# A change to a kernel

A Trainium2 kernel in Tile. Each change is traced through the code before it is run; then its result is given, and at the end why.

## The inputs

From the reference program:

~~~python
D_MODEL = 1024
BATCH = 1
SEQ = 256
DEPTH = 2
GRID_W = 64
CTX_LEN = 256
N_BRANCH = 3
BRANCH_W = 512
POOL_WINDOWS = (2, 4, 8, 16)
POOL_GROUPS = 4
POOL_GW = BRANCH_W // POOL_GROUPS
RWKV_HEADS = 8
RWKV_HD = BRANCH_W // RWKV_HEADS
DECAY_LORA = 32
ICLR_LORA = 32
GATE_LORA = 96
GN_EPS = 64e-5
NAT_HEADS = 8
NAT_HD = BRANCH_W // NAT_HEADS
NAT_KH_MAX = 8
NAT_KW = 16
NAT_SCALE = NAT_HD ** -0.5
D_FF = 2816
N_EXPERTS = 8
TOP_K = 2
N_DENSE = (DEPTH + 1) // 2
N_MOE = DEPTH // 2
RMS_EPS = 1e-6
IN_RWKV = 3 * BRANCH_W + 2 * DECAY_LORA + 2 * ICLR_LORA + GATE_LORA
OFF_RWKV = BRANCH_W
OFF_Q = OFF_RWKV + IN_RWKV
OFF_K = OFF_Q + BRANCH_W
OFF_V = OFF_K + BRANCH_W
OFF_GATE = OFF_V + BRANCH_W
IN_TOTAL = OFF_GATE + N_BRANCH * D_MODEL
kernel_name = 'hybrid_pool_rwkv7_nat_moe_dit'
~~~

The reference program's inputs, by name, type and shape:

~~~text
x: float32 [1, 256, 1024]
c: float32 [1, 1024]
ctx: float32 [1, 256, 1024]
c_ctx: float32 [1024]
w_mod: float32 [2, 1024, 6144]
b_mod: float32 [2, 6144]
norm_mix_g: float32 [2, 1024]
norm_ffn_g: float32 [2, 1024]
w_in: float32 [2, 1024, 6880]
pool_w: float32 [2, 4, 128, 128]
pool_scale: float32 [2, 512]
shift_mu: float32 [2, 2, 1760]
decay_w0: float32 [2, 2, 512]
decay_w2: float32 [2, 2, 32, 512]
iclr_a0: float32 [2, 2, 512]
iclr_a2: float32 [2, 2, 32, 512]
key_kk: float32 [2, 512]
key_ka: float32 [2, 512]
bonus_rk: float32 [2, 8, 64]
gn_g: float32 [2, 512]
gn_b: float32 [2, 512]
gate_g2: float32 [2, 96, 512]
nat_qn_g: float32 [2, 64]
nat_kn_g: float32 [2, 64]
nat_rpb: float32 [2, 8, 15, 31]
w_branch: float32 [2, 3, 512, 1024]
w_out: float32 [2, 1024, 1024]
ffn_w1: float32 [1, 1024, 2816]
ffn_w3: float32 [1, 1024, 2816]
ffn_w2: float32 [1, 2816, 1024]
router: float32 [1, 1024, 8]
moe_w1: float32 [1, 8, 1024, 2816]
moe_w3: float32 [1, 8, 1024, 2816]
moe_w2: float32 [1, 8, 2816, 1024]
~~~

## The kernel

This version passes the check below. Parts that the changes do not touch are left out, as marked.

~~~python
import math
from contextlib import ExitStack
import numpy as np
import concourse.bass as bass
import concourse.tile as tile
from concourse import mybir
from concourse._compat import with_exitstack
F32 = mybir.dt.float32
F32R = mybir.dt.float32r
I32 = mybir.dt.int32
AF = mybir.ActivationFunctionType
OP = mybir.AluOpType
AX = mybir.AxisListType
PSUM = bass.MemoryType.PSUM
DRAM = bass.MemoryType.DRAM
D = 1024
KD = 8
# ... lines 18 to 20 left out
KF = 22
NE = 8
FCH = [(0, 512), (512, 512), (1024, 512), (1536, 512), (2048, 512), (2560, 256)]
DECAY_C = math.exp(-0.5)
NEG = -1.0e30
V_PSC, V_MUP, V_MUN, V_W0, V_A0, V_KKK, V_KKA, V_BON, V_GNG, V_GNB, V_QN, V_KN, V_BMOD, V_NG = (
    0, 4, 18, 32, 40, 48, 52, 56, 60, 64, 68, 69, 70, 118)
V_N = 134
T_LO, T_GLO, T_K, T_R, T_V, T_Q, T_AK, T_AV, T_ZP, T_ZG = 0, 1, 2, 6, 10, 14, 18, 22, 26, 30
N_IN = 54
C_ID, C_MSK, C_I2, C_OB, C_ON, C_SEL, C_HC = 0, 128, 256, 320, 448, 576, 578
# ... lines 32 to 46 stand in the diff
        self.dbg = dbg or {}
        self.nlo = 0
        self.raw_bufs = None
        self.cpool = ctx.enter_context(tc.tile_pool(name="consts", bufs=1))
        self.dram = ctx.enter_context(tc.tile_pool(name="dr", bufs=1, space=DRAM))
        nc = self.nc
        cst = self.cpool.tile([128, C_N], F32, name="cst")
        nc.sync.dma_start(cst, I["cst"])
        self.cst = cst
        self.ident = cst[:, C_ID:C_ID + 128]
        self.mask = cst[:, C_MSK:C_MSK + 128]
        self.i2 = cst[:, C_I2:C_I2 + 64]
        self.ob = cst[:, C_OB:C_OB + 128]
        self.ones = cst[:, C_ON:C_ON + 128]
        hb = self.cpool.tile([8, 4, 128], F32R, name="hb")
        with tc.tile_pool(name="hb0", bufs=1) as hp:
            hb0 = hp.tile([8, 4, 128], F32, name="hb0")
            nc.sync.dma_start(hb0, I["heads"])
            nc.vector.tensor_copy(hb, hb0)
        self.hb = hb
        self.vec = []
        for l in range(2):
            v = self.cpool.tile([128, V_N], F32, name=f"vec{l}")
# ... lines 70 to 75 stand in the diff
    def psum(self, name, **banks):
        self.banks = banks
        self.ps = self.tc.tile_pool(name=f"ps{name}", bufs=1, space=PSUM, reuse_waits="tile")
        return self.ps
    def bank(self, tag, n):
        t = self.psp.tile([128, 512], F32, name=tag, tag=tag, bufs=self.banks[tag])
        return t[:, :n]
    def mm(self, n=512):
        return self.bank("mm", n)
    def sm(self, n=512):
        return self.bank("sm", n)
    def ch(self, n=512):
        return self.bank("ch", n)
    def u(self, n=512, dt=F32):
        t = (self.up if n == 512 else self.vp).tile([128, n], dt, name="u", tag=f"u{n}")
# ... lines 91 to 97 left out
    def split(self, hi, lo, src, hi_eng="act", lo_eng="dve"):
        nc = self.nc
        if hi_eng == "act":
            nc.scalar.copy(hi, src)
# ... lines 102 to 105 left out
    def wload(self, src, n, lo_eng=None, hi_eng="act"):
        raw = self.wp.tile([128, self.wn], F32, name="wraw", tag="wraw", bufs=self.raw_bufs)
        self.nc.sync.dma_start(raw[:, :n], src)
        hi = self.wp.tile([128, self.wn], F32R, name="whi", tag="whi")
        lo = self.wp.tile([128, self.wn], F32R, name="wlo", tag="wlo")
        if lo_eng is None:
# ... lines 112 to 115 left out
    def mm3(self, ps, parts):
        nc = self.nc
        n = len(parts)
        for i, (wh, wl, xh, xl) in enumerate(parts):
# ... lines 120 to 122 left out
    def rsqrt(self, src, n, scale, eps, floor=None):
        nc = self.nc
        x, y, t = (self.tiny.tile([128, n], F32, name="rs", tag="rs") for _ in range(3))
        if floor is None:
            nc.vector.tensor_scalar(x, src, scale, eps, op0=OP.mult, op1=OP.add)
# ... lines 128 to 130 left out
        nc.vector.tensor_scalar(y.bitcast(I32), t.bitcast(I32), -1.0, float(0x5F3759DF), op0=OP.mult, op1=OP.add)
        for _ in range(3):
            nc.vector.scalar_tensor_tensor(t, y, -0.5, y, op0=OP.mult, op1=OP.mult)
            nc.vector.tensor_tensor(t, t, x, op=OP.mult)
            nc.vector.scalar_tensor_tensor(y, t, 1.5, y, op0=OP.add, op1=OP.mult)
        return y
    def head_rsqrt(self, sq, n, scale, eps, floor=None):
        nc = self.nc
        nt = n // 128
        ss = self.sm(8 * nt)
        for c in range(4):
            for t in range(nt):
                nc.tensor.matmul(ss[:, 8 * t + 2 * c:8 * t + 2 * c + 2], sq[c][:, 128 * t:128 * t + 128],
                                 self.cst[:, C_HC:C_HC + 2], start=True, stop=True)
        y = self.rsqrt(ss, 8 * nt, scale, eps, floor)
        tp = self.sm(n)
        for t in range(nt):
            nc.tensor.transpose(tp[0:8, 128 * t:128 * t + 128], y[:, 8 * t:8 * t + 8], self.ident)
        hi, lo = (self.tiny.tile([8, 512], F32R, name="rh", tag="rh", bufs=4)[:, :n] for _ in range(2))
        self.split(hi, lo, tp[0:8, :], "act", "dve")
        return hi, lo
    def head_rows(self, rs, c, n):
        ps = self.sm(n)
# ... lines 154 to 166 left out
    def mod_part(self, l, j):
        nc = self.nc
        m = self.cpool.tile([128, KD, 2], F32, name=f"mod{l}_{j}")
        b = self.vec[l][:, V_BMOD + 8 * j:V_BMOD + 8 * j + 8]
        for half in range(2):
            ch = 2 * j + half
            ps = self.mm()
            for q in range(4):
                w = self.wp.tile([128, 2, 512], F32, name="wraw", tag="wraw", bufs=self.raw_bufs)
                nc.sync.dma_start(w, self.I["w_mod"][l, ch, :, 1024 * q:1024 * q + 1024])
                for kk in range(2):
                    g = 2 * (q % 2) + kk
                    nc.tensor.matmul(ps[32 * g:32 * g + 32, :], self.cs[:, 2 * q + kk, :], w[:, kk, :],
                                     start=q < 2, stop=q >= 2, tile_position=(0, 32 * g))
            row = self.scr()
            nc.scalar.copy(row, ps)
            pt = self.sm(8)
# ... lines 184 to 187 left out
            nc.vector.tensor_tensor(m[:, f0:f0 + 4], pt.rearrange("p (k i) -> p k i", i=2),
                                    b[:, f0:f0 + 4].unsqueeze(2).to_broadcast([128, 4, 2]), op=OP.add)
            yield 6.0
        if j in (1, 4):
            g = self.vec[l][:, V_NG + 8 * (j // 3):V_NG + 8 * (j // 3) + 8]
            nc.vector.tensor_scalar(m, m, 1.0, None, op0=OP.add)
            nc.vector.tensor_tensor(m, m, g.unsqueeze(2).to_broadcast([128, KD, 2]), op=OP.mult)
# ... lines 195 to 197 left out
    def norm_mod(self, x, l, which, lo, n, alloc, keep=False):
        nc = self.nc
        nt = n // 128
        ss = self.sm(KD * nt)
        for k in range(KD):
            sq = self.scr(n)
            nc.scalar.activation(sq, x[k], AF.Square)
            for t in range(nt):
                nc.tensor.matmul(ss[:, KD * t + k:KD * t + k + 1], sq[:, 128 * t:128 * t + 128], self.ones[:, 0:1],
                                 start=True, stop=True)
        s1 = self.tiny.tile([128, nt], F32, name="rs", tag="rs")
        nc.vector.tensor_reduce(s1, ss.rearrange("p (t k) -> p t k", k=KD), axis=AX.X, op=OP.add)
        r1 = self.rsqrt(s1, nt, 1.0 / D, 1e-6)
        dg = self.scr(n)
        rs = self.sm(n)
        for t in range(nt):
            s = slice(128 * t, 128 * t + 128)
# ... lines 215 to 217 left out
        res, full = [], []
        for k in range(KD):
            t = alloc(n, F32) if keep else self.scr(n)
            nc.vector.tensor_tensor(t, x[k], rs, op=OP.mult)
            for c0 in range(lo, lo + n, 256):
                i = 0 if c0 >= 256 else 1
                s = slice(c0 - lo, c0 - lo + 256)
                nc.vector.tensor_scalar(t[:, s], t[:, s], A[:, k, i:i + 1], B[:, k, i:i + 1],
                                        op0=OP.mult, op1=OP.add)
# ... lines 227 to 229 left out
            res.append((hi, lw))
            full.append(t)
        return (res, full) if keep else res
    def scr(self, n=512, dt=F32):
        t = self.sp.tile([128, n], dt, name="scr", tag="scr")
        return t
    def in_tile(self, l, j, full):
        hi, lo = self.wload(self.I["w_in"][l, j], 1024)
        n = 512 if full else 256
        ps = self.mm(n)
        s = slice(512 - n, 512)
# ... lines 241 to 243 left out
    def shifted(self, l, j, ps, pool, out=None):
        nc = self.nc
        v = self.vec[l]
        z = out if out is not None else pool(512, F32)
        nc.scalar.activation(z, ps, AF.Copy, scale=self.mu0[:, j:j + 1])
        z2, p2 = z.rearrange("p (s t) -> p s t", s=2), ps.rearrange("p (s t) -> p s t", s=2)
        nc.vector.scalar_tensor_tensor(z2[:, :, 1:], p2[:, :, :255], v[:, V_MUP + j:V_MUP + j + 1],
                                       z2[:, :, 1:], op0=OP.mult, op1=OP.add)
        nc.vector.scalar_tensor_tensor(z2[:, :, :255], p2[:, :, 1:], v[:, V_MUN + j:V_MUN + j + 1],
                                       z2[:, :, :255], op0=OP.mult, op1=OP.add)
# ... lines 254 to 261 left out
    def rwkv_front(self, l):
        nc, I, v = self.nc, self.I, self.vec[l]
        sv = self.sp_small
        self.mu0 = sv.tile([128, 14], F32, name="mu0")
        nc.vector.tensor_tensor(self.mu0, v[:, V_MUP:V_MUP + 14], v[:, V_MUN:V_MUN + 14], op=OP.add)
        nc.vector.tensor_scalar(self.mu0, self.mu0, -1.0, 1.0, op0=OP.mult, op1=OP.add)
        kah = sv.tile([128, 4], F32, name="kah")
        nc.vector.tensor_scalar(kah, v[:, V_KKA:V_KKA + 4], 0.5, None, op0=OP.mult)
        ka1 = sv.tile([128, 4], F32, name="ka1")
        nc.vector.tensor_scalar(ka1, kah, -1.0, 1.0, op0=OP.mult, op1=OP.add)
        hwa = sv.tile([128, 16], F32, name="hwa")
        nc.vector.tensor_scalar(hwa, v[:, V_W0:V_W0 + 16], 0.5, None, op0=OP.mult)
        lw = self.stp.tile([128, 512], F32, name="lw", bufs=1)
        scm = self.stp.tile([128, 512], F32, name="scm", bufs=1)
        nc.sync.dma_start(scm, I["starts"])
        nc.sync.dma_start(lw, I["lora"][l])
        self.g2 = sv.tile([96, 512], F32, name="g2")
        nc.sync.dma_start(self.g2, I["gate_g2"][l])
        self.gc = [sv.tile([128, 4, 8], F32, name=f"gc{d}") for d in range(2)]
        lo = self.shifted(l, 0, self.in_tile(l, T_LO, True), self.kz)
        nc.scalar.activation(lo[0:64, :], lo[0:64, :], AF.Tanh)
        yield 6.0
        def half_tanh(c, d, i):
            e, b = 64 * i + 32 * d, 8 * i + 4 * d + c
            ps = self.ch()
            nc.tensor.matmul(ps, lw[e:e + 32, 128 * c:128 * c + 128], lo[e:e + 32, :], start=True, stop=True,
                             tile_position=(e, 0))
# ... lines 289 to 292 left out
        for c in range(4):
            kc = self.shifted(l, 2 + c, self.in_tile(l, T_K + c, True), self.kz)
            kz.append(kc)
            kk = self.kz()
            nc.scalar.activation(kk, kc, AF.Square, scale=v[:, V_KKK + c:V_KKK + c + 1])
            kn.append(kk)
            yield 6.0
# ... lines 300 to 303 left out
        for c in range(4):
# ... lines 305 to 307 left out
            yield 6.0
            vc = self.shifted(l, 10 + c, self.in_tile(l, T_V + c, True), self.scr1)
            yield 6.0
            bz = []
            for d in range(2):
                st = self.stp.tile([128, 8, 5, 64], F32, name="st", tag="st")
                sw, sa = half_tanh(c, d, 0), half_tanh(c, d, 1)
                nc.gpsimd.tensor_scalar(sw, sw, 0.5, 0.5, op0=OP.mult, op1=OP.add)
                cs = self.scr1()
                nc.vector.tensor_tensor_scan(cs, scm, sw, 0.0, op0=OP.mult, op1=OP.add)
# ... lines 318 to 323 left out
                nc.vector.tensor_scalar(kd, sa, kah[:, c:c + 1], ka1[:, c:c + 1], op0=OP.mult, op1=OP.add)
                nc.vector.tensor_tensor(self.order(kd, 0), self.order(kd, 0), self.order(kc, d), op=OP.mult)
                s4 = lambda i, p=slice(0, 128): st[p, :, i, :].rearrange("p (s n) j -> p s n j", s=2)
                o4 = lambda a: self.c4(self.order(a, d))
                n4 = lambda a: self.c4(self.order(a, 0))
                H = (slice(0, 64), slice(64, 128))
                for p, i in zip(H, (2, 3)):
                    nc.vector.tensor_tensor(s4(i, p), n4(kd)[p], n4(iG)[p], op=OP.mult)
                nc.vector.scalar_tensor_tensor(iG, sa, 1.0, iG, op0=OP.add, op1=OP.mult)
                for p, i in zip(H, (3, 2)):
                    nc.vector.scalar_tensor_tensor(s4(i, p), n4(iG)[p], -0.5, o4(kk)[p], op0=OP.mult, op1=OP.mult)
                nc.vector.tensor_tensor(st[:, :, 1, 1:].rearrange("p (s n) j -> p s n j", s=2),
                                        n4(G)[:, :, :, :63], o4(kk)[:, :, :, 1:], op=OP.mult)
                nc.gpsimd.tensor_copy(st[:, :, 1, 0].rearrange("p (s n) -> p s n", s=2), o4(kk)[:, :, :, 0])
                nc.scalar.copy(s4(4), o4(vc))
                nc.gpsimd.tensor_tensor(s4(0), n4(G), o4(rc), op=OP.mult)
                nc.gpsimd.tensor_tensor(self.order(kd, 0), self.order(kd, 0), self.order(rc, d), op=OP.mult)
                bz.append(kd)
                lp = self.ch()
                l3 = lp.rearrange("p (n j) -> p n j", j=64)
                for n in range(8):
                    for hh, b in ((0, 3), (64, 2)):
                        nc.tensor.matmul(l3[hh:hh + 64, n, :], st[hh:hh + 64, n, b, :], st[hh:hh + 64, n, 1, :],
                                         start=True, stop=True, tile_position=(hh, hh))
                ls = self.scr1()
                nc.vector.tensor_tensor(ls.rearrange("p (n j) -> p n j", j=64), l3,
# ... lines 350 to 356 stand in the diff
            nc.vector.tensor_scalar(rkb, self.ob, v[:, V_BON + c:V_BON + c + 1], None, op0=OP.mult)
            nc.vector.tensor_tensor(self.order(bz[0], 0), self.order(bz[0], 0), self.order(bz[1], 1), op=OP.add)
            bp = self.ch()
            nc.tensor.matmul(bp, rkb, bz[0], start=True, stop=True)
            nc.vector.tensor_tensor(vc, bp, vc, op=OP.mult)
            nc.sync.dma_start(self.bonus[c], vc)
            yield 2.0
        glo = self.shifted(l, 1, self.in_tile(l, T_GLO, True), self.u)
        nc.scalar.activation(glo[0:96, :], glo[0:96, :], AF.Tanh, scale=0.5)
        nc.gpsimd.tensor_scalar(glo[0:96, :], glo[0:96, :], 0.5, 0.5, op0=OP.mult, op1=OP.add)
        self.glo = glo
        yield 6.0
    def kz(self, n=512, dt=F32):
        t = self.kzp.tile([128, n], dt, name="kz", tag="kz")
        return t
    def scr1(self, n=512, dt=F32):
        t = self.s1.tile([128, n], dt, name="s1", tag="s1")
# ... lines 374 to 400 stand in the diff
        S = None
        for n in range(8):
            need_o = need_ctx or n >= 4
# ... lines 404 to 413 stand in the diff
            c0 = 0 if need_o else 64
            for hh, p, q in H:
                g = self.ch()
                for c in range(4):
                    nc.tensor.matmul(g[:, 128 * c + c0:128 * c + 128],
                                     st[p, c, 2:4, :].rearrange("p a b -> p (a b)"),
                                     st[p, c, c0 // 64:2, :].rearrange("p a b -> p (a b)"),
                                     start=True, stop=True, tile_position=(p.start, 0))
                nc.vector.tensor_tensor(G[:, hh, :, c0:], g.rearrange("p (c x) -> p c x", c=4)[:, :, c0:],
                                        self.mask[:, c0:].unsqueeze(1).to_broadcast([128, 4, 128 - c0]), op=OP.mult)
            yield 2.0
            for hh, p, q in H:
                g = self.ch()
                idt = self.ident[p, p]
                for c in range(4):
                    nc.tensor.transpose(g[:, 64 * c:64 * c + 64], st[p, c, 2:4, :].rearrange("p a b -> p (a b)"), idt)
                for c in range(4):
                    nc.tensor.matmul(g[p, 256 + 64 * c:320 + 64 * c], st[p, c, 4, :], idt, start=True, stop=True,
                                     tile_position=(p.start, p.start))
                g4 = g.rearrange("p (x c j) -> p x c j", x=2, c=4)
                nc.scalar.copy(BK[:, hh], g4[:, 0])
                nc.scalar.copy(XV[p, hh], g4[p, 1])
            yield 2.0
            yp = self.ch(256)
            for c in range(4):
                for hh, p, q in H:
                    nc.tensor.matmul(yp[q, 64 * c:64 * c + 64], G[p, hh, c, 64:], XV[p, hh, c, :],
                                     start=True, stop=S is None, tile_position=(p.start, q.start))
                    if S is not None:
                        nc.tensor.matmul(yp[q, 64 * c:64 * c + 64], st[p, c, 1, :], S[p, c, :],
                                         start=False, stop=True, tile_position=(p.start, q.start))
            Y = pl.tile([128, 4, 64], F32, name="Y", tag="Y")
            nc.vector.tensor_copy(Y, yp.rearrange("p (c j) -> p c j", c=4))
            yield 2.0
            xp = self.ch(256)
            for c in range(4):
                for hh, p, q in H:
                    nc.tensor.matmul(xp[q, 64 * c:64 * c + 64], tt[q, c, :], Y[q, c, :],
                                     start=True, stop=True, tile_position=(q.start, q.start))
            x3 = xp.rearrange("p (c j) -> p c j", c=4)
            nc.vector.tensor_copy(XV[64:128, 0], x3[64:128])
            nc.scalar.copy(XV[0:64, 1], x3[0:64])
            yield 2.0
            if n < 7:
                sp = self.ch(256)
                for c in range(4):
                    for hh, p, q in H:
                        nc.tensor.matmul(sp[p, 64 * c:64 * c + 64], BK[:, hh, c, :], XV[:, hh, c, :],
                                         start=True, stop=True, tile_position=(0, p.start))
                s3 = sp.rearrange("p (c j) -> p c j", c=4)
                nS = pl.tile([128, 4, 64], F32, name="S", tag="S")
                gb = self.gc[d][:, :, n].unsqueeze(2).to_broadcast([128, 4, 64])
                if S is None:
                    nc.vector.tensor_tensor(nS, s3, gb, op=OP.mult)
                else:
                    nc.vector.tensor_tensor(nS, s3, S, op=OP.add)
                    nc.vector.tensor_tensor(nS, nS, gb, op=OP.mult)
            if need_o:
                op = self.ch(256)
                for c in range(4):
                    for hh, p, q in H:
                        if S is not None:
                            nc.tensor.matmul(op[p, 64 * c:64 * c + 64], S[p, c, :], st[p, c, 0, :],
                                             start=True, stop=False, tile_position=(p.start, p.start))
                        nc.tensor.matmul(op[p, 64 * c:64 * c + 64], XV[:, hh, c, :], G[:, hh, c, :64],
                                         start=S is None, stop=True, tile_position=(0, p.start))
# ... lines 480 to 489 stand in the diff
        nc, v = self.nc, self.vec[l]
        s = slice(512 - n, 512)
        sqs = []
        for c in range(4):
            w = self.wkv[c]
            mu = self.sm(n)
            nc.tensor.matmul(mu, self.ob, w, start=True, stop=True)
            nc.vector.scalar_tensor_tensor(w, mu, -1.0 / 64, w, op0=OP.mult, op1=OP.add)
            sq = self.ht(n)
            nc.scalar.activation(sq, w, AF.Square)
            sqs.append(sq)
        rs = self.head_rsqrt(sqs, n, 1.0 / 64, 64e-5)
        for c in range(4):
# ... lines 503 to 506 left out
            nc.vector.scalar_tensor_tensor(w, w, v[:, V_GNB + c:V_GNB + c + 1], bo, op0=OP.add, op1=OP.add)
            gp = self.sm(n)
            nc.tensor.matmul(gp, self.g2[:, 128 * c:128 * c + 128], self.glo[0:96, s], start=True, stop=True)
            nc.vector.tensor_tensor(w, w, gp, op=OP.mult)
    def head_norm(self, l, t0, full, gain, scale, eps):
        nc = self.nc
        n = 512 if full else 256
        ts, sqs = [], []
        for c in range(4):
            ps = self.in_tile(l, t0 + c, full)
# ... lines 517 to 520 left out
            ts.append(t)
            sqs.append(sq)
            yield 6.0 * n / 512
# ... lines 524 to 526 left out
        yield 3.0
        return ts
    def attention(self, l, c, full, qs, ks):
        nc, v = self.nc, self.vec[l]
        nq = 512 if full else 256
        q, k = qs[c], ks[c]
        vz = self.scr()
        nc.scalar.copy(vz, self.in_tile(l, T_AV + c, True))
        vp = self.sm()
        for t in range(4):
            nc.tensor.transpose(vp[:, 128 * t:128 * t + 128], vz[:, 128 * t:128 * t + 128], self.ident)
        vt = self.u()
        nc.vector.tensor_copy(vt, vp)
        yield 6.0
        out = self.u(nq)
        for lat in ((0, 1) if full else (1,)):
            nk = 512 if lat else 256
# ... lines 544 to 550 stand in the diff
                    nc.tensor.matmul(sp, q[p, q0 + 128 * qt:q0 + 128 * qt + 128], k[p, :nk], start=True, stop=True,
                                     tile_position=(64 * hh, 0))
                    if lat:
                        bt = self.ap_.tile([128, 256], F32, name="bt", tag="bt")
                        nc.sync.dma_start(bt, self.I["bias"][l, 2 * c + hh, qt])
                        nc.vector.tensor_tensor(sp[:, 256:], sp[:, 256:], bt, op=OP.add)
                    mx = self.ap_.tile([128, 2], F32, name="mx", tag="mx")
                    nc.vector.tensor_reduce(mx[:, 0:1], sp, axis=AX.X, op=OP.max, negate=True)
                    pr = self.scr(nk)
# ... lines 560 to 566 stand in the diff
                    for t in range(nk // 128):
                        nc.tensor.matmul(op[p, 128 * qt:128 * qt + 128], vt[:, 128 * t + 64 * hh:128 * t + 64 * hh + 64],
                                         pt[:, t], start=t == 0, stop=t == nk // 128 - 1, tile_position=(0, 64 * hh))
                nc.vector.tensor_copy(out[p, q0:q0 + 256], op[p, :])
                yield 5.0
        self.nat[c] = out
    def pool_branch(self, l, full):
        nc, v = self.nc, self.vec[l]
        n = 512 if full else 256
# ... lines 576 to 578 left out
        for g in range(4):
            ps = self.in_tile(l, T_ZP + g, full)
            win = 2 << g
            h = win // 2
            iv = self.pb.tile([128, 256], F32, name="iv", tag="iv", bufs=1)
            nc.sync.dma_start(iv, self.I["pinv"][g])
            t = self.scr(n)
            for i in range(ns):
                z = self.pb.tile([128, 272], F32, name="z", tag="z")
                nc.gpsimd.memset(z[:, 0:8], 0.0)
                nc.gpsimd.memset(z[:, 264:272], 0.0)
                nc.scalar.copy(z[:, 8:264], ps[:, 256 * i:256 * i + 256])
                cur, m, w = z, 272, 1
                while w < win:
                    nxt = self.pb.tile([128, 272], F32, name="z", tag="z")
                    nc.gpsimd.tensor_tensor(nxt[:, :m - w], cur[:, :m - w], cur[:, w:m], op=OP.add)
# ... lines 595 to 598 left out
            pp = self.sm(n)
# ... lines 600 to 603 left out
            yield 6.5
    def branch_split(self, tiles, n):
        res = []
        for t in tiles:
            hi = self.u(n, F32R)
            lo = self.u(n, F32R)
            self.split(hi, lo, t, "act", "pool")
            res.append((hi, lo))
        return res
    def gate_tile(self, l, b, f, full, pool):
        g = pool(512 if full else 256)
        self.nc.scalar.activation(g, self.in_tile(l, T_ZG + 8 * b + f, full), AF.Tanh, scale=0.5)
        return g
    def merge_branch(self, l, b, br, f, full, gate, acc):
        nc = self.nc
        n = 512 if full else 256
        hi, lo = self.wload(self.I["w_branch"][l, f, :, 512 * b:512 * b + 512], 512)
        ps = self.mm(n)
        self.mm3(ps, [(hi[:, 128 * k:128 * k + 128], lo[:, 128 * k:128 * k + 128], br[k][0], br[k][1])
                      for k in range(4)])
        nc.vector.scalar_tensor_tensor(gate, gate, 1.0, ps, op0=OP.add, op1=OP.mult)
        if acc is None:
            return gate
        nc.gpsimd.tensor_tensor(acc, acc, gate, op=OP.add)
        return acc
    def mixer(self, l, x, full, xnew, done=lambda: None):
        nc, tc = self.nc, self.tc
        n = 512 if full else 256
        self.tok0 = 512 - n
        self.nat, self.pool = [None] * 4, [None] * 4
# ... lines 634 to 640 stand in the diff
        self.sp_small = ex.enter_context(P("small", 1))
        self.tiny = ex.enter_context(P("tiny", 6))
        self.wp, self.wn, self.lo_mod, self.lo_pool = ex.enter_context(P("w", 2)), 1024, 2, 1
        self.raw_bufs = 2
        self.hp = ex.enter_context(P("h", 16))
        self.up = self.vp = ex.enter_context(P("u", self.n_u[l][0]))
        if not full:
            self.vp = ex.enter_context(P("v", self.n_u[l][1]))
        self.sp = ex.enter_context(P("scr", 4))
        with P("x", 8) as xp:
            xt = x(xp)
            self.h = self.norm_mod(xt, l, 0, 0, 512, self.ht)
            done()
        parts = iter(self.parts[l])
        def mods(k):
            for _ in range(k):
                for i in parts:
                    yield from self.mod_part(*i)
                    break
        def fill0():
# ... lines 661 to 677 stand in the diff
            for d in range(2):
                self.dump(f"ld{d}", self.ld[d])
                for c in range(4):
# ... lines 681 to 712 stand in the diff
        for c in range(4):
            self.dump(f"rw{c}", self.wkv[c])
            self.dump(f"nat{c}", self.nat[c])
            self.dump(f"pool{c}", self.pool[c])
        br = self.branch_split(self.wkv, n)
        m = []
        for f in range(8):
            a = self.merge_branch(l, 1, br, f, full, self.gate[f], self.acc[f])
# ... lines 721 to 723 left out
            m.append((hi, lo))
# ... lines 725 to 732 left out
        ex.close()
        return xt
    def residual(self, x, ps, g, n):
        for c0 in range(0, n, 256):
            i = 1 if n == 512 and c0 == 0 else 0
            s = slice(c0, c0 + 256)
            self.nc.vector.scalar_tensor_tensor(x[:, s], ps[:, s], g[:, i:i + 1], x[:, s], op0=OP.mult, op1=OP.add)
    def ffn(self, l, x):
        nc, tc = self.nc, self.tc
        with ExitStack() as ex:
            P = lambda name, bufs, **k: ex.enter_context(
                tc.tile_pool(name=f"{name}f{l}", bufs=bufs, reuse_waits="tile", **k))
            self.psp = ex.enter_context(self.psum(f"f{l}", mm=5, sm=3))
            self.tiny = P("tiny", 6)
            self.wp, self.wn, self.lo_mod, self.lo_pool = P("w", 4), 1024, 2, 1
            self.raw_bufs = 4
            self.sp = P("scr", 6)
            hp, up = P("h", 16), P("hid", 44)
# ... lines 751 to 753 left out
            for f in range(KF):
                pss = []
                for i in range(2):
# ... lines 757 to 760 left out
                    pss.append(ps)
# ... lines 762 to 767 left out
                hid.append((hi, lo))
            for f in range(KD):
                parts = []
                for k0 in range(0, KF, 8):
                    nk = min(8, KF - k0)
                    hi, lo = self.wload(self.I["ffn2"][f, :, 128 * k0:128 * (k0 + nk)], 128 * nk)
                    parts += [(hi[:, 128 * k:128 * k + 128], lo[:, 128 * k:128 * k + 128],
                               hid[k0 + k][0], hid[k0 + k][1]) for k in range(nk)]
# ... lines 776 to 778 left out
    def moe(self, l, x):
        nc, tc, I = self.nc, self.tc, self.I
        ident = self.ident
        with ExitStack() as ex:
            P = lambda name, bufs, **k: ex.enter_context(
                tc.tile_pool(name=f"{name}m", bufs=bufs, reuse_waits="tile", **k))
            self.psp = ex.enter_context(self.psum("e", mm=4, sm=4))
            self.tiny = P("tiny", 6)
            self.wp, self.wn, self.lo_mod, self.lo_pool = P("w", 6), 1024, 8, 0
            self.raw_bufs = 8
            one = P("one", 1)
            two = P("two", 2)
            ht = [[one.tile([128, D], F32R, name=f"ht{t}{i}") for i in range(2)] for t in range(2)]
            gate = [one.tile([128, NE], F32, name=f"gate{t}") for t in range(2)]
            msk = [one.tile([128, NE], F32, name=f"msk{t}") for t in range(2)]
            pos = [one.tile([128, NE], F32, name=f"pos{t}") for t in range(2)]
            acc = one.tile([128, KD, 256], F32, name="acc")
# ... lines 796 to 799 left out
            with ExitStack() as e2:
                Q = lambda name, bufs: e2.enter_context(tc.tile_pool(name=f"{name}m2", bufs=bufs, reuse_waits="tile"))
# ... lines 802 to 804 left out
                _, h = self.norm_mod(x, l, 1, 256, 256, al, keep=True)
                for t in range(2):
                    lg = self.sm(8)
# ... lines 808 to 813 left out
                    a, b = lgs.unsqueeze(1).to_broadcast([128, 8, 8]), lgs.unsqueeze(2).to_broadcast([128, 8, 8])
# ... lines 815 to 818 left out
                    nc.vector.tensor_tensor(c1, c1, c2, op=OP.add)
                    rank = two.tile([128, 8], F32, name="rank")
                    nc.vector.tensor_reduce(rank, c1, axis=AX.X, op=OP.add)
# ... lines 822 to 824 left out
                    nc.scalar.activation(gate[t], lgs, AF.Exp, bias=nm[:, 0:1])
                    nc.vector.tensor_tensor(gate[t], gate[t], msk[t], op=OP.mult)
                    nc.vector.tensor_reduce(nm[:, 1:2], gate[t], axis=AX.X, op=OP.add)
                    nc.vector.reciprocal(nm[:, 1:2], nm[:, 1:2])
                    nc.vector.tensor_scalar(gate[t], gate[t], nm[:, 1:2], None, op0=OP.mult)
                for t in range(2):
                    pp = self.sm(8)
# ... lines 832 to 835 left out
                for t in range(2):
                    for g in range(2):
                        tp = self.sm()
                        for k in range(4):
                            nc.tensor.transpose(tp[:, 128 * k:128 * k + 128],
                                                h[4 * g + k][:, 128 * t:128 * t + 128], ident)
                        s = slice(512 * g, 512 * g + 512)
                        nc.scalar.copy(ht[t][0][:, s], tp)
                        nc.vector.tensor_tensor(ht[t][1][:, s], tp, ht[t][0][:, s].bitcast(F32), op=OP.subtract)
            self.dump("gate0", gate[0])
            self.dump("gate1", gate[1])
            self.dump("pos1", pos[1])
            xep, hdp = P("xe", 1), P("hd", 7)
            nc.gpsimd.memset(acc, 0.0)
            cp = self.sm(8)
            for t in range(2):
                nc.tensor.matmul(cp, self.ones, msk[t], start=t == 0, stop=t == 1)
            most = one.tile([128, 1], F32, name="most")
            nc.vector.tensor_reduce(most, cp, axis=AX.X, op=OP.max)
            mosti = one.tile([128, 1], mybir.dt.int32, name="mosti")
            nc.vector.tensor_copy(mosti, most)
            self.experts(pos, msk, gate, ht, acc, two, xep, hdp)
            rv = nc.values_load(mosti[0:1, 0:1], min_val=0, max_val=256)
            with tc.If(rv > 128):
                for t in range(2):
                    nc.vector.tensor_scalar(pos[t], pos[t], -128.0, None, op0=OP.add)
                self.experts(pos, msk, gate, ht, acc, two, xep, hdp)
            self.dump("acc", acc)
            for f in range(KD):
                self.residual(x[f], acc[:, f], self.mod[l][5][:, f], 256)
    def experts(self, pos, msk, gate, ht, acc, two, xep, hdp):
        nxt = self.gather(0, pos, msk, gate, ht, two, xep)
        late = None
        for e in range(NE):
            cur = nxt
            hid = []
            for i, f in enumerate(FCH):
                self.hidden(e, f, cur, hid, two, hdp)
                if i == 1 and late:
                    self.scatter(*late, acc, xep)
            if e + 1 < NE:
                nxt = self.gather(e + 1, pos, msk, gate, ht, two, xep)
            late = (self.down(e, hid), cur)
        self.scatter(*late, acc, xep)
    def gather(self, e, pos, msk, gate, ht, two, xep):
# ... lines 881 to 883 left out
        stp = self.sm(256)
        gs = self.sm(2)
        for t in range(2):
            s = two.tile([128, 128], F32R, name="sel", tag="sel", bufs=4)
            nc.vector.tensor_scalar(s, iota, pos[t][:, e:e + 1], msk[t][:, e:e + 1], op0=OP.is_equal, op1=OP.mult)
            sel.append(s)
# ... lines 890 to 893 left out
        for t in range(2):
            nc.tensor.matmul(gs[:, 0:1], sel[t].bitcast(F32), gate[t][:, e:e + 1], start=t == 0, stop=t == 1)
# ... lines 896 to 907 left out
        for g in range(2):
            tp = self.sm()
            for k in range(4):
                nc.tensor.transpose(tp[:, 128 * k:128 * k + 128], xe[:, 512 * g + 128 * k:512 * g + 128 * k + 128], ident)
            t3 = tp.rearrange("p (k s) -> p k s", s=128)
# ... lines 913 to 915 left out
    def hidden(self, e, f, cur, hid, two, hdp):
        nc, I, ident = self.nc, self.I, self.ident
# ... lines 918 to 935 left out
        nk = fn // 128
        tp = self.sm(fn)
        for k in range(nk):
            nc.tensor.transpose(tp[:, 128 * k:128 * k + 128], a[:, 128 * k:128 * k + 128], ident)
        t3 = tp.rearrange("p (k s) -> p k s", s=128)
        hh = hdp.tile([128, 4, 128], F32R, name="hh", tag="hh")[:, :nk]
        hl = hdp.tile([128, 4, 128], F32R, name="hl", tag="hl")[:, :nk]
        nc.scalar.copy(hh, t3)
        nc.vector.tensor_tensor(hl, t3, hh.bitcast(F32), op=OP.subtract)
# ... lines 945 to 957 left out
    def scatter(self, ys, cur, acc, xep):
# ... lines 959 to 967 left out
        for f in range(0, KD, 2):
# ... lines 969 to 974 left out
            nc.vector.tensor_tensor(a, a, op, op=OP.add)
    def run(self, stop=None):
        nc, tc, I = self.nc, self.tc, self.I
# ... lines 978 to 981 left out
        with self.psum("0", mm=4, sm=4) as self.psp, tc.tile_pool(name="w0", bufs=4) as self.wp, \
                tc.tile_pool(name="scr0", bufs=2) as self.sp:
            self.raw_bufs = 4
            for i in [(0, 1), (0, 0)]:
                for _ in self.mod_part(*i):
                    pass
        def x0(pool):
            ts = []
            for k in range(KD):
                t = pool.tile([128, 512], F32, name="x0", tag="x0")
                nc.sync.dma_start(t, I["xT"][:, k])
                ts.append(t)
            return ts
        xs = self.dram.tile([KD, 128, 256], F32, name="xs")
        right = ExitStack()
        def keep():
            return x0(right.enter_context(tc.tile_pool(name="xr", bufs=8, side="right", reuse_waits="tile")))
        def x1(pool):
            return xt
        def x1_done():
            for k in range(KD):
                nc.sync.dma_start(xs[k], xt[k][:, 256:])
            right.close()
        def keep1():
            pool = self.ctx.enter_context(tc.tile_pool(name="xl", bufs=8, side="right", reuse_waits="tile"))
            ts = []
            for k in range(KD):
                t = pool.tile([128, 256], F32, name="xl", tag="xl")
                nc.sync.dma_start(t, xs[k])
                ts.append(t)
            return ts
        xt = self.mixer(0, x0, True, keep)
        if stop in ("front", "mix0"):
# ... lines 1015 to 1017 left out
            right.close()
            return
        self.ffn(0, xt)
        if stop == "ffn0":
            for k in range(KD):
                nc.sync.dma_start(self.out[k], xt[k][:, 256:])
            right.close()
# ... lines 1025 to 1031 left out
def backbone(ctx, tc, I, out, dbg=None, stop=None):
    Builder(ctx, tc, I, out, dbg).run(stop)
# ... lines 1034 to 1085 left out
def _layout(x, c, ctx, c_ctx, w_mod, b_mod, norm_mix_g, norm_ffn_g, w_in, pool_w, pool_scale, shift_mu, decay_w0,
# ... lines 1087 to 1095 left out
    A["xT"] = np.ascontiguousarray(np.concatenate([ctx[0], x[0]]).T.reshape(8, 128, 512).transpose(1, 0, 2))
# ... lines 1097 to 1143 left out
    for i, w in enumerate((moe_w1, moe_w3)):
# ... lines 1145 to 1148 left out
    A["moe13"] = m13
    A["moe2"] = np.ascontiguousarray(moe_w2[0].reshape(8, 22, 128, 1024).transpose(0, 2, 1, 3)).reshape(8, 128, 22528)
    return A
def kernel(**inputs):
    import concourse.bacc as _bacc
    from concourse.bass_utils import run_bass_kernel_spmd as _run
    nc = _bacc.Bacc("TRN2", target_bir_lowering=False, num_devices=1)
    arrays = _layout(**{k: np.asarray(v) for k, v in inputs.items()})
    aps = {k: nc.dram_tensor(f"in_{k}", a.shape, mybir.dt.from_np(a.dtype), kind="ExternalInput").ap()
           for k, a in arrays.items()}
    out = nc.dram_tensor("out", (8, 128, 256), F32, kind="ExternalOutput").ap()
    with tile.TileContext(nc) as tc:
        backbone(tc, aps, out)
    r = _run(nc, [{f"in_{k}": a for k, a in arrays.items()}], core_ids=[0])
    got = r.results[0]["out"]
    return np.ascontiguousarray(got.reshape(1024, 256).T).reshape(1, 256, 1024)
~~~

## The check

Each version is built for the chip and then run in the instruction-level simulator with its race detector on. The run must end, and the outputs must be finite and agree with the reference within bounds. A version can fail by a data race, a semaphore race, a deadlock, NaN or inf, wrong values, a read of memory that it has not written, or a refusal by the build. The simulator fills memory that was never written with NaN and refuses most reads of bytes that still belong to an earlier tile. Tile gives a tile its slot at its first write; tiles of one tag take their slots in the order in which the code first writes them, while other ready work may be reordered; a deadlock over slots is found when the kernel is built.

## Change 1, to the kernel above

~~~diff
--- before.py
+++ after.py
@@ -32,15 +32,23 @@
 C_N = 580
 R_TRI, R_IOTA, R_LT8 = 0, 128, 256
 R_N = 320
-def interleave(*gens):
-    live = [[0.0, i, g] for i, g in enumerate(gens)]
-    while live:
-        live.sort(key=lambda e: (e[0], e[1]))
-        e = live[0]
-        try:
-            e[0] += next(e[2])
-        except StopIteration:
-            live.pop(0)
+class Lanes:
+    def __init__(self, *gens):
+        self.now, self.live = 0.0, []
+        self.add(*gens)
+    def add(self, *gens):
+        n = len(self.live)
+        self.live += [[self.now, n + i, g] for i, g in enumerate(gens)]
+    def run(self, until=None):
+        while self.live:
+            e = min(self.live, key=lambda e: (e[0], e[1]))
+            self.now = e[0]
+            try:
+                e[0] += next(e[2])
+            except StopIteration:
+                self.live.remove(e)
+                if e[2] is until:
+                    return
 class Builder:
     def __init__(self, ctx, tc, I, out, dbg=None):
         self.ctx, self.tc, self.nc, self.I, self.out = ctx, tc, tc.nc, I, out
@@ -70,6 +78,14 @@
             nc.sync.dma_start(v, I["vec"][l])
             self.vec.append(v)
         self.mod = [[None] * 6 for _ in range(2)]
+    def first(self, gen, offset):
+        while True:
+            with self.tc.high_priority(offset):
+                try:
+                    t = next(gen)
+                except StopIteration:
+                    return
+            yield t
     def dump(self, name, ap):
         if name in self.dbg:
             self.nc.sync.dma_start(self.dbg[name], ap)
@@ -350,7 +366,7 @@
                                         self.mask[:, 64:128].unsqueeze(1).to_broadcast([128, 8, 64]), op=OP.mult)
                 nc.sync.dma_start(self.std[d][c], st.rearrange("p n x j -> p (n x j)"))
                 for hh in range(2):
-                    nc.sync.dma_start(self.ld[d][16 * c + 8 * hh:16 * c + 8 * hh + 8].rearrange("n s t -> s n t"),
+                    nc.sync.dma_start(self.ld[d][32 * hh + 8 * c:32 * hh + 8 * c + 8].rearrange("n s t -> s n t"),
                                       ls[64 * hh:64 * hh + 64].rearrange("p (n j) -> p n j", j=64))
                 yield 4.0
             rkb = self.scr1(128)
@@ -374,27 +390,62 @@
         return t
     def solve(self, d):
         nc = self.nc
-        L = [self.sv.tile([128, 32, 64 - 32 * i], F32, name=f"svL{i}", tag=f"svL{i}") for i in range(2)]
-        T = self.sv.tile([128, 32, 64], F32, name="svT", tag="svT")
-        for p in range(2):
-            for i in range(2):
-                nc.sync.dma_start(L[i][64 * p:64 * p + 64], self.ld[d][:, 32 * i:32 * i + 32, 32 * i:])
+        ld, td = self.ld[d], self.td[d]
+        U = self.sv.tile([128, 32, 32], F32, name="svU", tag="svU")
+        T = self.sv.tile([128, 32, 32], F32, name="svT", tag="svT")
+        for i in range(2):
+            b = slice(32 * i, 32 * i + 32)
+            nc.sync.dma_start(U[64 * i:64 * i + 64], ld[:, b, b])
+        M = self.sv.tile([128, 32, 32], F32, name="svM", tag="svM")
+        W = self.sv.tile([128, 32, 32], F32, name="svW", tag="svW")
+        V = self.V[d]
+        q0 = (64, 0)
+        for hh in range(2):
+            nc.sync.dma_start(M[q0[hh]:q0[hh] + 32],
+                              ld[32 * hh:32 * hh + 32, 0:32, 32:64].rearrange("n s t -> s n t"))
         nc.gpsimd.memset(T, 0.0)
-        Tf = T.rearrange("p a b -> p (a b)")
-        nc.gpsimd.memset(Tf[0:64, 0:2048:66], 1.0)
-        nc.gpsimd.memset(Tf[64:128, 1:2048:66], 1.0)
+        nc.gpsimd.memset(T.rearrange("p a b -> p (a b)")[:, 0:1024:33], 1.0)
+        nc.gpsimd.memset(V, 0.0)
         yield 3.0
-        for s in range(63):
-            nj, nt = s // 2 + 1, 63 - s
-            tmp = self.sv.tile([128, 528], F32, name="svt", tag="svt")
+        for s in range(31):
+            nj, nt = s + 1, 31 - s
+            tmp = self.sv.tile([128, 256], F32, name="svt", tag="svt")
             t3 = tmp[:, :nj * nt].rearrange("p (a b) -> p a b", b=nt)
-            nc.vector.tensor_tensor(t3, L[s // 32][:, s % 32, s % 32 + 1:].unsqueeze(1).to_broadcast([128, nj, nt]),
+            nc.vector.tensor_tensor(t3, U[:, s, s + 1:].unsqueeze(1).to_broadcast([128, nj, nt]),
                                     T[:, :nj, s].unsqueeze(2).to_broadcast([128, nj, nt]), op=OP.mult)
             nc.vector.tensor_tensor(T[:, :nj, s + 1:], T[:, :nj, s + 1:], t3, op=OP.add)
             yield 0.15 + nj * nt * 2.1e-3
-        for p in range(2):
-            nc.sync.dma_start(self.td[d][:, :, p, :], T[64 * p:64 * p + 64])
-        yield 2.0
+        nc.vector.tensor_copy(U[0:64], T[0:64].rearrange("p a b -> p b a"))
+        for i in range(2):
+            nc.sync.dma_start(td[:, i], T[64 * i:64 * i + 64])
+        nc.sync.dma_start(td[:, 2], U[0:64])
+        for hh in range(2):
+            q, h = q0[hh], slice(32 * hh, 32 * hh + 32)
+            nc.sync.dma_start(W[q:q + 32], td[h, 2].rearrange("n s t -> s n t"))
+            for i in range(2):
+                nc.sync.dma_start(V[q + 32 * i:q + 32 * i + 32, :, 32 * i:32 * i + 32],
+                                  td[h, i].rearrange("n s t -> s n t"))
+        yield 4.0
+        for step in range(2):
+            for k0 in range(0, 32, 16):
+                ps = self.ch()
+                for k in range(16):
+                    for q in q0:
+                        o = 32 * k
+                        if step == 0:
+                            nc.tensor.matmul(ps[q + 32:q + 64, o:o + 32], M[q:q + 32, k0 + k, :], W[q:q + 32, k0 + k, :],
+                                             start=True, stop=True, tile_position=(q, q + 32))
+                        else:
+                            nc.tensor.matmul(ps[q:q + 32, o:o + 32], M[q + 32:q + 64, k0 + k, :],
+                                             V[q + 32:q + 64, k0 + k, 32:], start=True, stop=True,
+                                             tile_position=(q + 32, q))
+                p3 = ps.rearrange("p (k t) -> p k t", t=32)
+                for q, cp in zip(q0, (nc.vector.tensor_copy, nc.scalar.copy)):
+                    if step == 0:
+                        cp(M[q + 32:q + 64, k0:k0 + 16], p3[q + 32:q + 64])
+                    else:
+                        cp(V[q:q + 32, k0:k0 + 16, 32:], p3[q:q + 32])
+                yield 2.0
     def core(self, d, need_ctx):
         nc, pl = self.nc, self.p2
         H = ((0, slice(0, 64), slice(64, 128)), (1, slice(64, 128), slice(0, 64)))
@@ -404,10 +455,7 @@
             st = pl.tile([128, 4, 5, 64], F32, name="stg", tag="stg")
             nc.sync.dma_start(st.rearrange("p c x j -> p c (x j)"),
                               self.std[d].rearrange("c p (n x) -> p c n x", n=8)[:, :, n])
-            tt = pl.tile([128, 4, 64], F32, name="ttg", tag="ttg")
-            tv = self.td[d].rearrange("(c h n) a p t -> h n (a p) c t", h=2, n=8)
-            for hh, p, q in H:
-                nc.sync.dma_start(tt[q], tv[hh, n])
+            tt = self.V[d].rearrange("p (c n) t -> p n c t", n=8)[:, n]
             G = pl.tile([128, 2, 4, 128], F32, name="G", tag="G")
             BK = pl.tile([128, 2, 4, 64], F32, name="BK", tag="BK")
             XV = pl.tile([128, 2, 4, 64], F32, name="XV", tag="XV")
@@ -480,10 +528,12 @@
                 o3 = op.rearrange("p (c j) -> p c j", c=4)
                 t0 = 256 * (n // 4) - self.tok0 + (64 * (n % 4) if d == 0 else 192 - 64 * (n % 4))
                 w = self.wk[:, :, t0:t0 + 64]
-                if d == 0:
+                if d == 1:
+                    o3 = o3[:, :, ::-1]
+                if n % 4 < 2:
                     nc.vector.tensor_copy(w, o3)
                 else:
-                    nc.vector.tensor_tensor(w, w, o3[:, :, ::-1], op=OP.add)
+                    nc.vector.tensor_tensor(w, w, o3, op=OP.add)
             S = nS
             yield 2.0
     def readout(self, l, n):
@@ -544,7 +594,7 @@
             q0 = (256 if lat else 0) if full else 0
             for hh in range(2):
                 p = slice(64 * hh, 64 * hh + 64)
-                op = self.sm(256)
+                op = self.ch(256)
                 for qt in range(2):
                     pt = self.ap_.tile([128, 4, 128], F32, name="pt", tag="pt", bufs=3)
                     sp = self.sm(nk)
@@ -560,7 +610,7 @@
                     nc.scalar.activation(pr, sp, AF.Exp, bias=mx[:, 0:1], accum_out=mx[:, 1:2])
                     nc.vector.reciprocal(mx[:, 1:2], mx[:, 1:2])
                     nc.vector.tensor_scalar(pr, pr, mx[:, 1:2], None, op0=OP.mult)
-                    tp = self.sm(nk)
+                    tp = self.ch(nk)
                     for t in range(nk // 128):
                         nc.tensor.transpose(tp[:, 128 * t:128 * t + 128], pr[:, 128 * t:128 * t + 128], self.ident)
                     nc.scalar.copy(pt[:, :nk // 128], tp.rearrange("p (t q) -> p t q", q=128))
@@ -634,7 +684,7 @@
         self.std = [self.dram.tile([4, 128, 2560], F32, name=f"std{l}{d}") for d in range(2)]
         self.bonus = [self.dram.tile([128, 512], F32, name=f"bon{l}{c}") for c in range(4)]
         self.ld = [self.dram.tile([64, 64, 64], F32, name=f"ld{l}{d}") for d in range(2)]
-        self.td = [self.dram.tile([64, 32, 2, 64], F32, name=f"td{l}{d}") for d in range(2)]
+        self.td = [self.dram.tile([64, 3, 32, 32], F32, name=f"td{l}{d}") for d in range(2)]
         ex = ExitStack()
         P = lambda name, bufs, **k: tc.tile_pool(name=f"{name}{l}", bufs=bufs, reuse_waits="tile", **k)
         self.psp = ex.enter_context(self.psum(f"m{l}", mm=3, sm=2, ch=3))
@@ -661,17 +711,12 @@
             self.qs = yield from self.head_norm(l, T_Q, full, self.vec[l][:, V_QN:V_QN + 1], 1.0, 64e-6)
             self.ks = yield from self.head_norm(l, T_AK, True, self.vec[l][:, V_KN:V_KN + 1], 1.0 / 64, 1e-6)
             yield from self.pool_branch(l, full)
-            self.acc = [None] * 8
-            br = self.branch_split(self.pool, n)
-            for f in range(8):
-                self.acc[f] = self.merge_branch(l, 0, br, f, full, self.gate_tile(l, 0, f, full, self.u), None)
-                yield 8.0 * n / 512
         with ExitStack() as ef:
             self.stp = ef.enter_context(P("st", 2))
             self.s1 = ef.enter_context(P("s1", 9))
             self.kzp = ef.enter_context(P("kz", 9))
             self.pb = ef.enter_context(P("pb", 4))
-            interleave(self.rwkv_front(l), fill0())
+            Lanes(self.first(self.rwkv_front(l), 100000), fill0()).run()
         if self.stop == "front":
             for c in range(4):
                 self.dump(f"bonus{c}", self.bonus[c])
@@ -681,32 +726,40 @@
                     self.dump(f"st{d}{c}", self.std[d][c])
             ex.close()
             return
-        er = ExitStack()
-        self.p2 = er.enter_context(P("p2", 2, side="right"))
         wkp = ex.enter_context(P("wk", 1))
         self.wk = wkp.tile([128, 4, n], F32, name="wk")
         self.wkv = [self.wk[:, c, :] for c in range(4)]
-        def fill1():
+        self.acc = [None] * 8
+        self.gate = [None] * 8
+        pb = self.branch_split(self.pool, n)
+        def fill_attention():
             for c in range(4):
                 yield from self.attention(l, c, full, self.qs, self.ks)
             br = self.branch_split(self.nat, n)
             for f in range(8):
                 self.acc[f] = self.merge_branch(l, 2, br, f, full, self.gate_tile(l, 2, f, full, self.u), self.acc[f])
                 yield 8.0 * n / 512
-            self.gate = []
+        def fill_pool():
             for f in range(8):
-                self.gate.append(self.gate_tile(l, 1, f, full, self.u))
+                self.acc[f] = self.merge_branch(l, 0, pb, f, full, self.gate_tile(l, 0, f, full, self.u), None)
+                yield 8.0 * n / 512
+            for f in range(8):
+                self.gate[f] = self.gate_tile(l, 1, f, full, self.u)
                 yield 5.0 * n / 512
-        def rwkv0():
-            yield from self.solve(0)
-            yield from self.core(0, full)
-            yield from self.core(1, full)
-        def rwkv1():
-            yield 60.0
-            yield from self.solve(1)
-        with P("att", 2) as self.ap_, P("sv", 1) as self.sv:
-            interleave(rwkv0(), rwkv1(), fill1(), mods(10))
-        er.close()
+            yield from mods(10)
+        def both(a, b):
+            for t, _ in zip(a, b):
+                yield t
+        vp = ex.enter_context(P("V", 1))
+        self.V = [vp.tile([128, 32, 64], F32, name=f"V{d}") for d in range(2)]
+        with P("att", 2) as self.ap_:
+            with P("sv", 2) as self.sv:
+                chain = both(self.solve(0), self.solve(1))
+                lanes = Lanes(chain, fill_attention(), fill_pool())
+                lanes.run(chain)
+            with P("p2", 2) as self.p2:
+                lanes.add(both(self.core(0, full), self.core(1, full)))
+                lanes.run()
         for c in range(4):
             self.dump(f"wkv{c}", self.wkv[c])
         self.readout(l, n)
~~~

### Trace

1. The hunks, in the diff's order.
   - `interleave` becomes the class `Lanes`, with `now`, `add` and `run(until)`.
   - New `first` wraps each step in `tc.high_priority`.
   - `ld` rows are reordered from 16c+8hh to 32hh+8c.
   - `solve` is rewritten. Its tiles svU, svT, svM, svW are [128,32,32] and svt is [128,256], in pool `sv`. It writes persistent `self.V[d]` and uses `ch` banks.
   - `core` drops `ttg` and reads `tt` as a view of `V[d]`.
   - The `wk` write is chosen by `n % 4 < 2`, and d == 1 is flipped beforehand.
   - In attention, `op` and `tp` move from tag sm to tag ch.
   - `td` becomes [64,3,32,32].
   - In the mixer, the pool merges move out of `fill0` and `acc`/`gate` become preset lists. There are now two fill lanes, `both(...)` pairs the solves and the cores, `sv` has bufs 2, `p2` has bufs 2 in a nested scope, and pool `V` is new.

2. `Lanes`. With live times [0, 0, 0], `min` picks the lowest time, then the lowest index. `remove` drops the ended lane, and `until` is compared by identity with the `chain` generator. After `lanes.run(chain)` returns, `add` starts the cores at `self.now`, with index n ≥ 0. An equal index cannot break the key function, because `min` compares only the key tuple. This closes.

3. `ld` order. The writer stores row 32hh+8c+n for head half hh, chunk c and step n. The core reads `V[d].rearrange("p (c n) t -> p n c t", n=8)[:, n]`, so middle index 8c+n must hold row 32hh+8c+n. `V[q+32i : ...]` is loaded from `td[h, i]` with h = 32hh..32hh+31, and "n s t -> s n t" puts n in the middle. For hh = 0, q = 64, and the core pairs hh = 0 with q = 64:128. The orders agree.

4. Solve loops.
   - U holds diagonal block 0 on partitions 0–63 and block 1 on 64–127.
   - s=0: nj=1, nt=31, 31 elements. s=15: 16·16=256, exactly the svt width. s=30: 31·1=31. None exceeds 256.
   - The diagonal memset `0:1024:33` hits 32 elements.
   - T[0:64] is copied transposed into U[0:64], then stored to `td[:, 2]`. U's last scan read (s=30) comes before it in program order, and Tile tracks that dependency.
   - `td` is written before W and V are loaded from it, and Tile tracks the DRAM tile.

5. Solve matmuls. Is every operand legal and written?
   - Step 0: stationary M[q:q+32] and moving W[q:q+32] start at q = 64 or 0. The output starts at q+32 = 96 or 32, with position (q, q+32), so it matches.
   - The result is copied into M[q+32:q+64], the rows step 1 uses as its stationary operand.
   - Step 1: moving operand V[q+32:q+64, :, 32:] was loaded with i = 1. The output at q has position (q+32, q).
   - W is the transpose of block 0's T, so the stationary/moving algebra gives M^T·T0^T = (T0·M)^T. Step 1 then yields (T0·M)·T1, the off-diagonal block.
   - Each ps has 16 slices of 32 columns, 512 in all, one bank. The evacuations on VectorE and ScalarE touch one bank in different quadrants. The Trainium skill's PSUM page says different quadrants may be accessed together, and Tile orders same-bank pairs anyway. This closes.

6. `wk` writes with both directions interleaved. For d=0, n=0..3 goes to columns 0, 64, 128, 192. For d=1 it goes to 192, 128, 64, 0. At n=0,1 the two directions cover all four blocks by copy; at n=2,3 each adds onto a block the other copied earlier in code. For n=4..7 the pattern repeats at +256. The lockstep of `both` puts every copy before its add. This closes.

7. `acc` order. The attention lane merges with `self.acc[f]`, while the pool lane sets it with `None`. If attention came first, its part would be lost. In the full case attention yields 6+20=26 per c, so its merges begin at 104, and the eighth pool merge runs at 56. In the short case the times are 64 against 28. The pool lane is first, so this closes.

8. Tag `u` count, full case. All eight gates are emitted by time 99, before the nat split at 104. Live at the last split: acc 8, gate 8, glo 1, earlier splits 6, nat[3] 1, new hi and lo 2, which makes 26. The earlier code needed about 25 (qs 4, ks 4, split 8, acc 8, glo 1). The values in `n_u` are in left-out lines, so this stays undecided.

9. SBUF per partition. The old sv (8192+4096+8192+2112=22592) and old p2 (2·16384=32768) made 55360 bytes together. The new V of 16384 plus sv of 2·(4·4096+1024)=34816 gives 51200. V plus p2 at 2·15360 gives 47104. Space shrinks here.

10. Does `p2` with bufs 2 serve two cores at once? `pl = self.p2` in both, and the tags "stg", "G", "BK", "XV", "Y", "S" carry no d. `both` does `zip(a, b)`: one step of core 0, then one step of core 1. G, BK, XV and Y are used within a single n, so two slots hold one tile per core. Core 0's tile of step n is finished without needing its successor, so these can turn over.

11. Tag "S" differs, because a tile survives into the next n. By hand:
   - n=0: core 0 writes S0a by `nc.vector.tensor_tensor(nS, s3, gb, op=OP.mult)` into slot 1. Core 1 writes S1a into slot 2. `S = nS` keeps each for the next trip.
   - n=1, core 0: `nS = pl.tile([128, 4, 64], F32, name="S", tag="S")` is a third tile. Its first write is `nc.vector.tensor_tensor(nS, s3, S, op=OP.add)`, which reads S0a. Slot 1 cannot be freed before that instruction, which itself needs a slot. S0a is also read afterwards by `nc.tensor.matmul(op[p, ...], S[p, c, :], st[p, c, 0, :]`.
   - Could slot 2 be freed instead? S1a is read by core 1's n=1 instruction `nc.vector.tensor_tensor(nS, s3, S, op=OP.add)`, whose output S1b is the fourth tile of the tag. Tiles of a tag get slots in code order, so S1b waits behind S0b.
   - So S0b waits for S0a or S1a. S0a waits for the instruction that writes S0b. S1a waits for the write of S1b, which waits for S0b. This is a cycle.

12. Can reordering avoid it? The four first writes of tag "S" keep code order, and both reads of the old S are real data dependencies. Before the change core 1 followed core 0, so only S and nS were live and two slots sufficed. Now three are needed at once. `n < 7` holds at n=1 in both layers, and the condition does not depend on `need_ctx`. The cycle is certain on every schedule of layer 0.

13. Attention on `ch` with three banks. `op` is first written after `tp` of qt=0 and the step has no yield inside. `op` plus the next `tp` needs two of the three banks, and the cores' and solves' `ch` tiles also begin and end inside one step. This closes.

14. Weighing. Solve's layout, matmul positions, `wk` order, `acc` order and space all close. The `u` count is only possible, and points to the same class. The "S" tag with two slots for two lockstepped recurrences is certain, and is forecast to stop the build as a deadlock over slots at core step n=1 of layer 0.

Verdict before the run: it deadlocks (chance of passing: 3 in 100).

### Result

The version deadlocked.

~~~text
DeadlockException: Deadlock detected!
Tile S_3661 (needed by I-3662, InstTensorTensor from kernel.py::517) is waiting for a slot of tag 'S' (without tag= or offset=, a tile's tag is its name) of pool 'p20' (bufs=2); all of that tag's slots are held by S_3283, S_3304.
Tile stg_4036 (needed by I-4037, InstDMACopy from kernel.py::456) is waiting for a slot of tag 'stg' (without tag= or offset=, a tile's tag is its name) of pool 'p20' (bufs=2); all of that tag's slots are held by stg_3712, stg_3729.
Tile ch_3849 (needed by I-3850, InstMatmult from kernel.py::488) is waiting for a slot of tag 'ch' (without tag= or offset=, a tile's tag is its name) of pool 'psm0' (bufs=3); all of that tag's slots are held by ch_3652, ch_3682, ch_3830.
Tile scr_4248 (needed by I-4249, InstActivation from kernel.py::610) is waiting for a slot of tag 'scr' (without tag= or offset=, a tile's tag is its name) of pool 'scr0' (bufs=4); all of that tag's slots are held by scr_3950, scr_3965, scr_4076, scr_4091.
Tile bt_5139 (needed by I-5140, InstDMACopy from kernel.py::605) is waiting for a slot of tag 'bt' (without tag= or offset=, a tile's tag is its name) of pool 'att0' (bufs=2); all of that tag's slots are held by bt_4416, bt_4438.
Tile sm_4414 (needed by I-4415, InstMatmult from kernel.py::601) is waiting for a slot of tag 'sm' (without tag= or offset=, a tile's tag is its name) of pool 'psm0' (bufs=2); all of that tag's slots are held by sm_4241, sm_4263.
Tile mm_4602 (needed by I-4603, InstMatmult from kernel.py::136) is waiting for a slot of tag 'mm' (without tag= or offset=, a tile's tag is its name) of pool 'psm0' (bufs=3); all of that tag's slots are held by mm_4153, mm_4292, mm_4509.
Tile whi_4842 (needed by I-4844, InstTensorCopy from kernel.py::117) is waiting for a slot of tag 'whi' (without tag= or offset=, a tile's tag is its name) of pool 'w0' (bufs=2); all of that tag's slots are held by whi_4598, whi_4638.
[cut]
~~~

## Trying a fix

Step 11 found this fault: S_3661 waits for tag 'S' of pool 'p20' (bufs=2), held by S_3283 and S_3304, the first states of the paired cores. A repair must let each recurrence hold its old and new state, so each direction gets its own tag; the message is cut.

~~~diff
--- before.py
+++ after.py
@@ -510,5 +510,5 @@
                                          start=True, stop=True, tile_position=(0, p.start))
                 s3 = sp.rearrange("p (c j) -> p c j", c=4)
-                nS = pl.tile([128, 4, 64], F32, name="S", tag="S")
+                nS = pl.tile([128, 4, 64], F32, name="S", tag=f"S{d}")
                 gb = self.gc[d][:, :, n].unsqueeze(2).to_broadcast([128, 4, 64])
                 if S is None:
~~~

Tags S0 and S1 get two slots each, enough for S and nS of one core; the other p2 tags end within one n. The pool grows by 2048 bytes to 32768, so V plus p2 is 49152, below the 51200 of V plus sv. The main risk is tag u: 26 live tiles against a left-out n_u, which the cut message may hide. A pass is more likely than not. Chance of passing: 72 in 100.

The patched version passed the check.

The run confirms that two slots for each direction remove the stop, and that the values behind `n_u` suffice, which the try left open; the patched version was not run on a chip. It does not show whether 26 is the exact peak of tag u. The patch cures the fault for the check. It adds no order and keeps the whole change, at a cost of 2048 bytes per partition in `p2`. A `bufs` of 4 on the one tag would be another place to mend.

## Why change 1 failed

The deciding rule is Tile's: a tile takes its slot at its first write, in code order within a tag. When that write reads the tile whose slot it would need, another slot has to be free. The lifetimes come from the code, where `S = nS` carries a state into the next trip. Before the change `yield from self.core(1, full)` followed core 0, so only S and nS were live at once.

On a chip. The build stops while the instructions are being ordered, so no program exists and nothing reaches a chip.

The trace in hindsight. The forecast was right. Step 11 decided it, with step 12 closing the escape through reordering. Recounted: three states are needed at core 0's n=1 add; 22592 + 32768 = 55360 bytes before, 51200 and 47104 after; svt peaks at 16·16 = 256. The failing run confirms the "S" cycle and settles no other doubt. Step 8 rests on the left-out `n_u` values. The patched version changes only the tag of the state and passes, so `n_u` is large enough for tag u in both layers; the pass does not prove the count of 26 itself.

To carry over. When two loop-carried recurrences that ran one after the other are interleaved over a shared pool, count, for each tag with tiles that live into the next trip, those tiles for both recurrences, plus the one being written, and compare that with `bufs`.
